# A change to a kernel

A Trainium2 kernel in raw Bass. Each change is traced through the code before it is run; then its result is given, and at the end why.

## The inputs

From the reference program:

~~~python
D_MODEL = 1024
BATCH = 1
SEQ = 1024
DEPTH = 1
DEC_BATCH = 8
DEC_SEQ = 8
PAST_LEN = 1024
PAGE_SIZE = 128
N_META = 16
HEAD_DIM = 64
N_HEADS_A = 8
N_HEADS_B = 8
N_IDX_HEADS = 8
IDX_DIM = 64
TOP_K_MAX = 256
Q_BLOCK = 128
ROPE_THETA = 10000.0
D_FF = 2816
CONV_W = 3
RMS_EPS = 1e-6
WIDTH_A = N_HEADS_A * HEAD_DIM
WIDTH_B = N_HEADS_B * HEAD_DIM
SPLIT_SIZES = (WIDTH_A, WIDTH_A, WIDTH_A, N_IDX_HEADS * IDX_DIM, IDX_DIM, N_IDX_HEADS,
               WIDTH_B, WIDTH_B, WIDTH_B, D_MODEL, D_MODEL)
IN_WIDTH = sum(SPLIT_SIZES)
kernel_name = 'hybrid_dsa_stickbreaking_convffn_step'
_drawn_inputs = setup_inputs
def setup_inputs(seed: int = 0) -> dict:
    key = jax.random.key(seed)
    ks = jax.random.split(key, 24)
    n_pages = PAST_LEN // PAGE_SIZE
    n_phys = (DEC_BATCH * n_pages * 5) // 4
    nrm = lambda k, shape, scale: jax.random.normal(k, shape, jnp.float32) * scale
    page_table = jax.random.permutation(ks[8], n_phys)[:DEC_BATCH * n_pages]
    page_table = page_table.reshape(DEC_BATCH, n_pages).astype(jnp.int32)
    return {
        'x_prompt': nrm(ks[0], (BATCH, SEQ, D_MODEL), 1.0),
        'x_sample': nrm(ks[1], (DEC_BATCH, DEC_SEQ, D_MODEL), 1.0),
        'cache_k_a': nrm(ks[2], (DEPTH, n_phys, PAGE_SIZE, N_HEADS_A, HEAD_DIM), 1.0),
        'cache_v_a': nrm(ks[3], (DEPTH, n_phys, PAGE_SIZE, N_HEADS_A, HEAD_DIM), 1.0),
        'cache_k_idx': nrm(ks[4], (DEPTH, n_phys, PAGE_SIZE, IDX_DIM), 1.0),
        'cache_k_b': nrm(ks[5], (DEPTH, n_phys, PAGE_SIZE, N_HEADS_B, HEAD_DIM), 1.0),
        'cache_v_b': nrm(ks[6], (DEPTH, n_phys, PAGE_SIZE, N_HEADS_B, HEAD_DIM), 1.0),
        'state_conv': nrm(ks[7], (DEPTH, DEC_BATCH, CONV_W - 1, D_FF), 1.0),
        'page_table': page_table,
        'meta_tokens': nrm(ks[9], (N_META, D_MODEL), 1.0),
        'g_attn': 1.0 + nrm(ks[10], (DEPTH, D_MODEL), 0.02),
        'w_in': nrm(ks[11], (DEPTH, D_MODEL, IN_WIDTH), D_MODEL ** -0.5),
        'w_branch_a': nrm(ks[12], (DEPTH, WIDTH_A, D_MODEL), WIDTH_A ** -0.5),
        'w_branch_b': nrm(ks[13], (DEPTH, WIDTH_B, D_MODEL), WIDTH_B ** -0.5),
        'w_o': nrm(ks[14], (DEPTH, D_MODEL, D_MODEL), D_MODEL ** -0.5),
        'g_ffn': 1.0 + nrm(ks[15], (DEPTH, D_MODEL), 0.02),
        'w_up': nrm(ks[16], (DEPTH, D_MODEL, 2 * D_FF), D_MODEL ** -0.5),
        'conv_w': nrm(ks[17], (DEPTH, CONV_W, D_FF), CONV_W ** -0.5),
        'conv_b': nrm(ks[18], (DEPTH, D_FF), 0.02),
        'w_down': nrm(ks[19], (DEPTH, D_FF, D_MODEL), D_FF ** -0.5),
        'g_final': 1.0 + nrm(ks[20], (D_MODEL,), 0.02),
    }
def setup_inputs(seed=0):
    import zlib
    import numpy as np
    out = dict(_drawn_inputs(seed))
    spreads = {}
    factors = {'g_attn': 2.88, 'g_ffn': 2.851, 'conv_b': 5.402, 'g_final': 2.923}
    for name, (base, spread) in spreads.items():
        noise = np.random.default_rng([zlib.crc32(name.encode()), seed]).standard_normal(out[name].shape)
        drawn = base * np.exp(spread * noise) if base else spread * noise
        out[name] = jnp.asarray(drawn.astype(out[name].dtype))
    for name, factor in factors.items():
        out[name] = (out[name] * factor).astype(out[name].dtype)
    return out
~~~

## The kernel

This version passes the check below. Parts that the changes do not touch are left out, as marked.

~~~python
from contextlib import ExitStack, contextmanager
import numpy as np
import concourse.bass as bass
import concourse.mybir as mybir
F32 = mybir.dt.float32
F32R = mybir.dt.float32r
BF16 = mybir.dt.bfloat16
I32 = mybir.dt.int32
ALU = mybir.AluOpType
ACT = mybir.ActivationFunctionType
AX = mybir.AxisListType
P = 128
# ... lines 13 to 16 left out
NP_ROWS = META + SEQ
NB, NQ = 8, 8
# ... lines 19 to 22 left out
HD = 64
PAIRS = HEADS // 2
# ... lines 25 to 29 left out
NT = (NP_ROWS + P - 1) // P
# ... lines 31 to 35 left out
SK = PAST + NQ
# ... lines 37 to 44 left out
    def __init__(self, sem, n=0):
        self.sem, self.n = sem, n
# ... lines 47 to 49 left out
def tile_rows(t):
    return P if t < NT - 1 else TAIL
def key_width(t):
    return min((t + 1) * P, NP_ROWS)
def chunks(width, size=512):
    return [(a, min(size, width - a)) for a in range(0, width, size)]
def norm_transpose(nc, ctx, tag, load_rows, x_all, sums, gamma, ident, hi, lo, packed, prefetch=None):
    def sb(name, shape, dt=F32):
        return ctx.enter_context(nc.sbuf_tensor(f"{tag}_{name}", shape, dt))
    def sem(name):
        return nc.alloc_semaphore(f"{tag}_{name}")
# ... lines 61 to 69 left out
    rows_in = [sem(f"rows_in{t}") for t in range(NT)] if load_rows is not None else None
    gain_in, squared, newton, rooted, normed = (sem("gain_in"), sem("squared"), sem("newton"), sem("rooted"),
                                                sem("normed"))
    turns, hi_out, lo_out = sem("turns"), sem("hi_out"), sem("lo_out")
# ... lines 74 to 161 left out
def projections(nc, ctx, w_in, cos, sin, hi, lo, w_raw, raw_in, proj):
    def sb(name, shape, dt=F32):
        return ctx.enter_context(nc.sbuf_tensor(f"pr_{name}", shape, dt))
    def sem(name):
        return nc.alloc_semaphore(f"pr_{name}")
# ... lines 167 to 201 left out
    with nc.Block() as block:
# ... lines 203 to 248 left out
        def _(dve):
# ... lines 250 to 258 left out
            def rotary(k, v, t, width, turned):
# ... lines 260 to 271 left out
                half = HD // 2
# ... lines 273 to 310 left out
class Steps:
    def __init__(self, sem, per, unit=1):
        self.sem, self.per, self.unit = sem, per, unit
    def credit(self, engine):
        engine.sem_inc(self.sem, self.per * self.unit)
    def at(self, i, n):
        return self.per * self.unit * i + (self.per + n + 1) * self.unit
def wait_apart(engine, *waits):
    values = [steps.at(i, n) for steps, i, n in waits]
    if not isinstance(waits[0][1], int):
        values = [engine.to_reg(v) for v in values]
    engine.wait_ge(waits[0][0].sem, 1)
    for (steps, _, _), value in zip(waits, values):
        engine.wait_ge(steps.sem, value)
def last_user(n, ring, per):
    return n - ring if n >= ring else max(x for x in range(per) if x % ring == n % ring) - per
def sample_index(nc, ctx, proj, cache, pages, sel8, ident, scores_out):
    def sb(name, shape, dt=F32):
        return ctx.enter_context(nc.sbuf_tensor(f"si_{name}", shape, dt))
    def sem(name):
        return nc.alloc_semaphore(f"si_{name}")
    CH = chunks(SK, SK // 3)
    NC = len(CH)
# ... lines 334 to 350 left out
    numbers_in, rows_in, padded = sem("numbers_in"), sem("rows_in"), sem("padded")
# ... lines 352 to 355 left out
    turns = Steps(sem("turns"), 2)
    turned_out = Steps(sem("turned_out"), 2)
    dotted = Steps(sem("dotted"), 2 * NC)
# ... lines 359 to 361 left out
    masked = Steps(sem("masked"), 2)
# ... lines 363 to 511 left out
def prompt_index(nc, ctx, proj, sample_scores, ident, scores):
    def sb(name, shape, dt=F32):
        return ctx.enter_context(nc.sbuf_tensor(f"pi_{name}", shape, dt))
    def sem(name):
        return nc.alloc_semaphore(f"pi_{name}")
    UNITS = [(t, hh) for t in INDEX_TILES for hh in range(2)]
    DOTS = [(2 * k + hh, hh, t, a, n) for k, t in enumerate(INDEX_TILES) for a, n in chunks(key_width(t))
            for hh in range(2)]
    NU, ND, RING, NR = len(UNITS), len(DOTS), 6, 4
# ... lines 521 to 530 left out
    keys_in, weights_in, rows_in = sem("keys_in"), sem("weights_in"), sem("rows_in")
# ... lines 532 to 534 left out
    turns = Steps(sem("turns"), len(GROUPS))
    q_out = Steps(sem("q_out"), len(GROUPS))
    dotted = Steps(sem("dotted"), ND)
# ... lines 538 to 540 left out
    with nc.Block() as block:
        @block.sync
        def _(sp):
# ... lines 544 to 546 left out
            with sp.Fori(0, PAIRS) as i:
                sp.wait_ge(turns.sem, turns.at(i, -1))
                sp.dma_start(q_rows[:], tiled[:, :, bass.ds(O_QI + P * i, P)]).then_inc(rows_in, 16)
# ... lines 550 to 564 left out
        def _(pe):
# ... lines 566 to 574 left out
            with pe.Fori(0, PAIRS) as i:
                pe.wait_ge(rows_in, 16 * i + 16)
                for g, (t0, n) in enumerate(GROUPS):
                    pe.wait_ge(q_out.sem, q_out.at(i, last_user(g, 2, len(GROUPS))))
# ... lines 579 to 581 left out
                for c, (u, hh, t, a, n) in enumerate(DOTS):
                    if hh == 0:
                        pe.wait_ge(q_out.sem, q_out.at(i, t // 4))
                        pe.wait_ge(relued.sem, relued.at(i, last_user(c + 1, RING, ND)))
                    own = slice(hh * HD, (hh + 1) * HD)
                    pe.matmul(dots[c % RING][:, 0:n], q_t[own, t * P:(t + 1) * P], k_t[own, a:a + n],
                              start=True, stop=True).then_inc(dotted.sem, 1)
        @block.scalar
        def _(act):
            for x in (q_out, relued):
                x.credit(act)
            for g, (t0, n) in enumerate(GROUPS):
                act.wait_ge(keys_turned, g + 1)
                act.activation(k_t[:, t0 * P:(t0 + n) * P], dots[g][:, 0:n * P], ACT.Copy).then_inc(keys_out, 1)
            with act.Fori(0, PAIRS) as i:
                act.wait_ge(dotted.sem, dotted.at(i, -1))
# ... lines 598 to 601 left out
                for c, (u, hh, t, a, n) in enumerate(DOTS):
                    act.wait_ge(dotted.sem, dotted.at(i, c))
                    if a == 0:
                        act.wait_ge(added.sem, added.at(i, last_user(u, NR, NU)))
# ... lines 606 to 609 left out
        def _(dve):
            added.credit(dve)
            dve.wait_ge(weights_in, 16)
            dve.tensor_scalar(w_rows[:], w_in_rows[:], HEADS ** -0.5, None, ALU.mult).then_inc(scaled, 1)
# ... lines 614 to 616 left out
            with dve.Fori(0, PAIRS) as i:
                for u, (t, hh) in enumerate(UNITS):
# ... lines 619 to 621 left out
                    dve.scalar_tensor_tensor(scores[0:r, t, 0:w], relu[u % NR][0:r, 0:w],
                                             w_rows[0:r, t, bass.ds(2 * i + hh, 1)], scores[0:r, t, 0:w],
                                             ALU.mult, ALU.add).then_inc(added.sem, 1)
class Bisection:
    BITS, TURNS = 31, PAIRS
# ... lines 627 to 630 left out
        def sb(name, dt=F32):
            return ctx.enter_context(nc.sbuf_tensor(f"bi_{name}", [P, n], dt))
# ... lines 633 to 644 left out
    def begin(self, dve):
# ... lines 646 to 657 left out
        dve.tensor_scalar(self.one[:], self.pos[:], -1.0, 1.0, ALU.mult, ALU.add).then_inc(self.begun, 1)
        dve.wait_ge(self.begun, 4)
    def part(self, dve, i, n, parts):
        steps, tiles = self.steps, len(INDEX_TILES)
        for x in range(n * self.PER * tiles // parts, (n + 1) * self.PER * tiles // parts):
# ... lines 663 to 666 left out
            if j == 0:
# ... lines 668 to 670 left out
                dve.tensor_tensor(self.thr[:], self.cand[:].bitcast(F32), self.sign[:],
                                  ALU.mult).then_inc(steps.sem, 1)
# ... lines 673 to 682 left out
def top_k(nc, ctx, search, masks, sample_mask):
    def sb(name, shape, dt=F32):
        return ctx.enter_context(nc.sbuf_tensor(f"tk_{name}", shape, dt))
    def sem(name):
        return nc.alloc_semaphore(f"tk_{name}")
# ... lines 688 to 704 left out
    def vector(dve):
# ... lines 706 to 719 left out
        dve.tensor_tensor(thr[:], search.cand[:].bitcast(F32), search.sign[:], ALU.mult).then_inc(ended, 1)
# ... lines 721 to 725 left out
        dve.tensor_scalar(need[:], search.count[:], -1.0, float(TOPK), ALU.mult, ALU.add).then_inc(ended, 1)
        n = 4
        for j, t in enumerate(INDEX_TILES):
# ... lines 729 to 735 left out
            dve.scalar_tensor_tensor(rk, rk, need[:, j:j + 1], eq, ALU.is_le, ALU.mult).then_inc(ended, 1)
# ... lines 737 to 739 left out
            dve.tensor_scalar(masks[:, t, 0:w], eq, -1.0, -NEG, ALU.add, ALU.mult).then_inc(ended, 1)
# ... lines 741 to 746 left out
QW = 384
# ... lines 748 to 752 left out
def stick(nc, ctx, proj, ident, search, out_t):
    def sb(name, shape, dt=F32):
        return ctx.enter_context(nc.sbuf_tensor(f"st_{name}", shape, dt))
    def sem(name):
        return nc.alloc_semaphore(f"st_{name}")
    UNITS = []
    for g, (g0, g1) in enumerate(Q_GROUPS):
        top = (g1 - 1) // P
        for kt in range(top, -1, -1):
            q0 = max(kt * P, g0)
            UNITS.append((g, kt, q0, g1 - q0, kt == top, kt == 0, kt * P >= g0))
    NU, NG, R = len(UNITS), len(Q_GROUPS), 3
# ... lines 765 to 770 left out
    v_rows = sb("v_rows", [P, NT, P])
# ... lines 772 to 775 left out
    prob = [sb(f"prob{b}", [P, 2, QW]) for b in range(R)]
# ... lines 777 to 781 left out
    rows_in, v_in = sem("rows_in"), sem("v_in")
    const_made = sem("const_made")
    turns = Steps(sem("turns"), 2)
# ... lines 785 to 793 left out
    powered = Steps(sem("powered"), NU)
    prob_cut = Steps(sem("prob_cut"), len(DIAG))
    used = Steps(sem("used"), NU)
    o_out = Steps(sem("o_out"), NG)
# ... lines 798 to 801 left out
    with nc.Block() as block:
        @block.sync
        def _(sp):
            def load_rows(i):
                sp.dma_start(q_rows[:], tiled[:, :, bass.ds(O_QB + P * i, P)]).then_inc(rows_in, 16)
                sp.dma_start(k_rows[:], tiled[:, :, bass.ds(O_KB + P * i, P)]).then_inc(rows_in, 16)
            def body(i, last):
                sp.wait_ge(used.sem, used.at(i, -1))
                sp.dma_start(v_rows[:], tiled[:, :, bass.ds(O_VB + P * i, P)]).then_inc(v_in, 16)
# ... lines 811 to 813 left out
                for g, (g0, g1) in enumerate(Q_GROUPS):
                    sp.wait_ge(o_out.sem, o_out.at(i, g))
# ... lines 816 to 824 left out
        def _(pool):
# ... lines 826 to 830 left out
            for x in (soft_cut, prob_cut, summed, cleared):
                x.credit(pool)
            def cut(tile, kt):
                r = tile_rows(kt)
# ... lines 835 to 837 left out
            with pool.Fori(0, PAIRS) as i:
                def add_up(m):
                    g, kt, q0, w, first, last, diag = UNITS[m]
                    r, at, end = tile_rows(kt), q0 - Q_GROUPS[g][0], Q_GROUPS[g][1] - Q_GROUPS[g][0]
# ... lines 842 to 857 left out
                for n in range(NU + LAG):
# ... lines 859 to 864 left out
                    if m in diag_no:
                        wait_apart(pool, (powered, i, m))
                        cut(prob[m % R], UNITS[m][1]).then_inc(prob_cut.sem, 1)
        @block.tensor
        def _(pe):
            for x in (turns, scored, completed, used):
                x.credit(pe)
            pe.wait_ge(const_made, 3)
            def score(i, n):
                g, kt, q0, w, first, last, diag = UNITS[n]
                wait_apart(pe, (powered, i, last_user(n, R, NU)))
                for hh in range(2):
                    own = slice(hh * HD, (hh + 1) * HD)
                    ins = pe.matmul(z[n % R][:, hh, 0:w], k_t[own, kt * P:(kt + 1) * P], q_t[own, q0:q0 + w],
                                    start=True, stop=True)
                ins.then_inc(scored.sem, 1)
            def complete(i, n):
                g, kt, q0, w, first, last, diag = UNITS[n]
                r = tile_rows(kt)
# ... lines 884 to 899 left out
            def use(i, n):
                g, kt, q0, w, first, last, diag = UNITS[n]
                r = tile_rows(kt)
                if diag:
                    pe.wait_ge(prob_cut.sem, prob_cut.at(i, diag_no[n]))
                else:
                    pe.wait_ge(powered.sem, powered.at(i, n))
                if first:
                    pe.wait_ge(o_out.sem, o_out.at(i, last_user(g, 2, NG)))
                at = q0 - Q_GROUPS[g][0]
                for hh in range(2):
                    own = slice(hh * HD, (hh + 1) * HD)
                    ins = pe.matmul(o[g % 2][own, at:at + w], v_rows[0:r, kt, own], prob[n % R][0:r, hh, 0:w],
                                    start=first, stop=True, skip_group_check=True)
                ins.then_inc(used.sem, 1)
            with pe.Fori(0, PAIRS) as i:
                pe.wait_ge(rows_in, 32 * i + 32)
                pe.wait_ge(powered.sem, powered.at(i, -1))
                for rows, turn in ((q_rows, 0), (k_rows, 1)):
                    for t in range(NT):
                        bank = z[2 * turn][:, t // 4, :] if t < 8 else z[1][:, turn, :]
                        ins = pe.transpose(bank[:, (t % 4) * P:(t % 4 + 1) * P], rows[:, t, :], ident[:])
# ... lines 922 to 924 left out
                for n in range(NU + USE_LAG):
# ... lines 926 to 929 left out
                    if n == USE_LAG:
                        pe.wait_ge(v_in, 16 * i + 16)
# ... lines 932 to 934 left out
        def _(act):
            for x in (q_out, logged, powered):
                x.credit(act)
            load_exp_ln(nc, act)
            with act.Fori(0, PAIRS) as i:
                act.wait_ge(turns.sem, turns.at(i, 0))
                act.activation(q_t[:, 0:8 * P].rearrange("p (a n) -> p a n", a=2), z[0][:], ACT.Copy,
                               scale=HD ** -0.5)
                act.activation(q_t[:, 8 * P:9 * P], z[1][:, 0, 0:P], ACT.Copy,
                               scale=HD ** -0.5).then_inc(q_out.sem, 1)
                for n in range(NU + LAG):
                    if n < NU:
                        g, kt, q0, w = UNITS[n][:4]
                        r = tile_rows(kt)
                        x = low[n % R][0:r, :, 0:w]
                        act.wait_ge(scored.sem, scored.at(i, n))
                        act.wait_ge(softened.sem, softened.at(i, last_user(n, R, NU)))
# ... lines 952 to 956 left out
                    if n >= LAG:
                        m = n - LAG
                        g, kt, q0, w = UNITS[m][:4]
                        r = tile_rows(kt)
                        act.wait_ge(completed.sem, completed.at(i, m))
                        act.wait_ge(used.sem, used.at(i, last_user(m, R, NU)))
                        act.activation(prob[m % R][0:r, :, 0:w], z[m % R][0:r, :, 0:w],
                                       ACT.Exp).then_inc(powered.sem, 1)
        @block.vector
        def _(dve):
            for x in (k_out, softened, o_out):
                x.credit(dve)
            for b in range(NG):
                stored[b].credit(dve)
            search.begin(dve)
            with dve.Fori(0, PAIRS) as i:
# ... lines 973 to 975 left out
                def evacuate(g):
                    g0, g1 = Q_GROUPS[g]
                    dve.wait_ge(used.sem, used.at(i, LAST[g]))
                    dve.wait_ge(stored[g].sem, stored[g].at(i, -1))
                    dve.tensor_copy(staged[g][:, 0:g1 - g0], o[g % 2][:, 0:g1 - g0]).then_inc(o_out.sem, 1)
                def soften(m):
                    g, kt, q0, w = UNITS[m][:4]
                    r = tile_rows(kt)
                    dve.wait_ge(logged.sem, logged.at(i, 3 * m + 2))
                    before = last_user(m, R, NU)
# ... lines 986 to 990 left out
                for n in range(NU):
                    soften(n)
                    search.part(dve, i, n, NU + 2)
                    if n - 4 in LAST:
                        evacuate(LAST.index(n - 4))
                search.part(dve, i, NU, NU + 2)
                evacuate(NG - 1)
                search.part(dve, i, NU + 1, NU + 2)
def sparse(nc, ctx, proj, ident, masks, masking, out_t):
    def sb(name, shape, dt=F32):
        return ctx.enter_context(nc.sbuf_tensor(f"sp_{name}", shape, dt))
    def sem(name):
        return nc.alloc_semaphore(f"sp_{name}")
    NS, NTB, R = 4, 2, 3
    DOTS = [(t, c, a, w, hh) for t in range(NT) for c, (a, w) in enumerate(chunks(key_width(t))) for hh in range(2)]
    TURNS = [(t, hh, k0, min(4, t + 1 - k0)) for t in range(NT) for hh in range(2) for k0 in range(0, t + 1, 4)]
    dots_of = [[c for c, d in enumerate(DOTS) if d[0] == t] for t in range(NT)]
    turns_of = [[c for c, d in enumerate(TURNS) if d[0] == t] for t in range(NT)]
    assert NT % R == 0
    q_rows, k_rows, v_rows = sb("q_rows", [P, NT, P]), sb("k_rows", [P, NT, P]), sb("v_rows", [P, NT, P])
    q_t, k_t = sb("q_t", [P, ROWS]), sb("k_t", [P, ROWS])
    prob = [[sb(f"prob{b}_{hh}", [P, NP_ROWS]) for hh in range(2)] for b in range(R)]
    prob_t = [[sb(f"prob_t{b}_{hh}", [P, NT, P]) for hh in range(2)] for b in range(2)]
    top = [sb(f"top{b}", [P, 2, 4]) for b in range(R)]
# ... lines 1015 to 1025 stand in the diff
    masked = Steps(sem("masked"), len(DOTS))
# ... lines 1027 to 1033 stand in the diff
    o_out = Steps(sem("o_out"), NT)
    stored = Steps(sem("stored"), 1, 16)
    tiled = proj.rearrange("(t p) n -> p t n", p=P)
    QK = [("q", 0, 4), ("k", 0, 4), ("q", 4, 4), ("k", 4, 4), ("both", 8, 1)]
    def half(hh):
        return slice(hh * HD, (hh + 1) * HD)
    with nc.Block() as block:
        @block.sync
        def _(sp):
            stored.credit(sp)
            def load_rows(i):
                sp.dma_start(q_rows[:], tiled[:, :, bass.ds(O_QA + P * i, P)]).then_inc(rows_in, 16)
                sp.dma_start(k_rows[:], tiled[:, :, bass.ds(O_KA + P * i, P)]).then_inc(rows_in, 16)
            def body(i, last):
                sp.wait_ge(used.sem, used.at(i, -1))
                sp.dma_start(v_rows[:], tiled[:, :, bass.ds(O_VA + P * i, P)]).then_inc(v_in, 16)
                if not last:
                    sp.wait_ge(qk_turned.sem, qk_turned.at(i, 4))
                    load_rows(i + 1)
                sp.wait_ge(o_out.sem, o_out.at(i, NT - 1))
                sp.dma_start(out_t[bass.ds(i, 1), :, 0:NP_ROWS].rearrange("a p n -> p (a n)"),
                             o_all[:, 0:NP_ROWS]).then_inc(stored.sem, 16)
            load_rows(0)
            with sp.Fori(0, PAIRS - 1) as i:
                body(i, False)
            body(PAIRS - 1, True)
            masking[1](sp)
            sp.wait_ge(stored.sem, stored.at(PAIRS - 1, 0))
# ... lines 1062 to 1071 stand in the diff
                    a, w, hh = DOTS[c][2:]
                    if hh == 0:
                        pe.wait_ge(qk_out.sem, qk_out.at(i, 4 if t == 0 else max(2 * (t // 4) + (t < NT - 1), 4 * (a > 0))))
                        pe.wait_ge(masked.sem, masked.at(i, last_user(c + 1, NS, len(DOTS))))
                    pe.matmul(dots[c % NS][:, 0:w], q_t[half(hh), t * P:(t + 1) * P], k_t[half(hh), a:a + w],
                              start=True, stop=True).then_inc(dotted.sem, 1)
            def turn(i, t):
# ... lines 1079 to 1091 stand in the diff
                pe.wait_ge(o_out.sem, o_out.at(i, last_user(t, 2, NT)))
# ... lines 1093 to 1099 stand in the diff
                pe.wait_ge(rows_in, 32 * i + 32)
                pe.wait_ge(masked.sem, masked.at(i, -1))
                pe.wait_ge(turns_out.sem, turns_out.at(i, -1))
                for b, (what, t0, n) in enumerate(QK):
                    for t in range(t0, t0 + n):
                        for k, rows in enumerate([q_rows, k_rows] if what == "both"
                                                 else [q_rows if what == "q" else k_rows]):
                            at = (t - t0 + k) * P
                            ins = pe.transpose(banks[b][:, at:at + P], rows[:, t, :], ident[:])
                    ins.then_inc(qk_turned.sem, 1)
                for n in range(NT + 3):
                    if n < NT:
                        score(i, n)
                    if 2 <= n < NT + 2:
                        turn(i, n - 2)
# ... lines 1115 to 1120 stand in the diff
            for x in (qk_out, powered, turns_out):
                x.credit(act)
            banks = [x[:] for x in dots] + [turned[0][:].rearrange("p a n -> p (a n)")]
            with act.Fori(0, PAIRS) as i:
                for b, (what, t0, n) in enumerate(QK):
                    act.wait_ge(qk_turned.sem, qk_turned.at(i, b))
                    at = slice(t0 * P, (t0 + n) * P)
                    if what in ("q", "both"):
                        ins = act.activation(q_t[:, at], banks[b][:, 0:n * P], ACT.Copy, scale=HD ** -0.5)
                    if what in ("k", "both"):
                        from_k = P if what == "both" else 0
                        ins = act.activation(k_t[:, at], banks[b][:, from_k:from_k + n * P], ACT.Copy)
                    ins.then_inc(qk_out.sem, 1)
                for n in range(NT + 2):
                    if 1 <= n <= NT:
                        t = n - 1
                        r, w = tile_rows(t), key_width(t)
                        act.wait_ge(lowest.sem, lowest.at(i, t))
                        act.wait_ge(parted.sem, parted.at(i, last_user(t, R, NT)))
                        for hh in range(2):
                            x = prob[t % R][hh][0:r, 0:w]
                            act.activation(x, x, ACT.Exp, bias=low[t % R][0:r, hh:hh + 1],
                                           accum_out=total[t % R][0:r, hh:hh + 1]).then_inc(powered.sem, 1)
                    if n >= 2:
                        t = n - 2
                        r = tile_rows(t)
                        act.wait_ge(used.sem, used.at(i, last_user(t, 2, NT)))
                        for c in turns_of[t]:
                            hh, k0, m = TURNS[c][1:]
                            w = tile_rows(k0)
                            act.wait_ge(turns.sem, turns.at(i, c))
                            act.activation(prob_t[t % 2][hh][0:w, k0:k0 + m, 0:r], turned[c % NTB][0:w, 0:m, 0:r],
# ... lines 1153 to 1159 stand in the diff
                def evacuate(t):
                    dve.wait_ge(used.sem, used.at(i, t))
# ... lines 1162 to 1168 stand in the diff
                        r = tile_rows(t)
                        dve.wait_ge(turns.sem, turns.at(i, turns_of[t - R][-1] if t >= R
                                                        else turns_of[t - R][-1] - len(TURNS)))
                        dve.wait_ge(lowest.sem, lowest.at(i, last_user(t, R, NT)))
                        for c in dots_of[t]:
                            k, a, w, hh = DOTS[c][1:]
                            wait_apart(dve, (dotted, i, c))
                            dve.tensor_tensor_reduce(prob[t % R][hh][0:r, a:a + w], dots[c % NS][0:r, 0:w],
                                                     masks[0:r, t, a:a + w], 1.0, LEAST, ALU.add, ALU.max,
                                                     top[t % R][0:r, hh, k:k + 1]).then_inc(masked.sem, 1)
                        dve.wait_ge(masked.sem, masked.at(i, dots_of[t][-1]))
                        dve.wait_ge(powered.sem, powered.at(i, last_user(2 * t + 1, 2 * R, 2 * NT)))
                        dve.tensor_reduce(low[t % R][0:r, :], top[t % R][0:r, :, 0:len(dots_of[t]) // 2], AX.X, ALU.max,
# ... lines 1182 to 1195 stand in the diff
                    evacuate(t)
def sample_attn(nc, ctx, proj, caches, pages, own2, spread, mine, strict, forbid, ident, sample_mask, out_ts,
                next_weights, next_place, next_in):
    def sb(name, shape, dt=F32):
        return ctx.enter_context(nc.sbuf_tensor(f"sa_{name}", shape, dt))
    def sem(name):
        return nc.alloc_semaphore(f"sa_{name}")
    A, B = 0, 1
    COLS = (O_QA, O_KA, O_VA), (O_QB, O_KB, O_VB)
    NU, RING = NB, 3
    HALVES = 2 * NU
    QUAD = P // PAIRS
    IN_HALF = 16 * PAGES
    page_no = sb("page_no", [1, NB * PAGES], I32)
    q_rows = [sb(f"q_rows{b}", [P, NB // 2, HD]) for b in range(2)]
    q_t = [[sb(f"q_t{b}_{s}", [P, NB // 2, PAIRS, QUAD]) for s in range(2)] for b in range(2)]
    masks = sb("masks", [P, NB // 2, SK], BF16)
    new_keys = [sb(f"new_keys{b}", [NB * NQ, WB]) for b in range(2)]
    new_keys_t = [sb(f"new_keys_t{b}", [P, PAIRS, NB * NQ]) for b in range(2)]
    new_values = [sb(f"new_values{b}", [P, WB]) for b in range(2)]
# ... lines 1216 to 1218 left out
    prob = [sb(f"prob{b}", [P, SK]) for b in range(2)]
# ... lines 1220 to 1225 left out
    top, low, total, part = (sb(n, [P, 1]) for n in ("top", "low", "total", "part"))
    all_out = [sb(f"all_out{b}", [P, PAIRS, NB * NQ]) for b in range(2)]
    z = [ctx.enter_context(nc.psum_tensor(f"sa_z{b}", [P, 3, 512], F32)) for b in range(2)]
    turned = [ctx.enter_context(nc.psum_tensor(f"sa_turned{k}", [P, 512], F32)) for k in range(2)]
    numbers_in, rows_in, masks_in, stored = sem("numbers_in"), sem("rows_in"), sem("masks_in"), sem("stored")
# ... lines 1231 to 1233 left out
    turns = [sem(f"turns{k}") for k in range(2)]
    emptied = [sem(f"emptied{k}") for k in range(2)]
    dotted, masked, logged, softened, log_a = (sem("dotted"), sem("masked"), sem("logged"), sem("softened"),
                                               sem("log_a"))
    powered, shared, new_spread, new_turned, new_out = (sem("powered"), sem("shared"), sem("new_spread"),
# ... lines 1239 to 1253 left out
    with nc.Block() as block:
# ... lines 1255 to 1290 left out
        def _(pool):
# ... lines 1292 to 1296 left out
            pool.wait_ge(rows_in, 16 * (2 * 2 * HEADS + 4))
            for b in range(2):
                for i in range(NB // 2):
                    ins = pool.tensor_tensor(q_wide[b][:, i, :, :], q_rows[b][:, i:i + 1, :].to_broadcast([P, 2, HD]),
                                             own2[:, :, None].to_broadcast([P, 2, HD]), ALU.mult)
                ins.then_inc(widened, 1)
            for u in range(NU):
                b = u % 2
                pool.wait_ge(powered, u + 1)
                if u:
                    pool.wait_ge(new_turned, u)
                pool.tensor_tensor(prob_new[:], prob[b][:, None, PAST:SK].to_broadcast([P, NB, NQ]),
                                   mine[:, u // 2, :, None].to_broadcast([P, NB, NQ]), ALU.mult).then_inc(new_spread, 1)
        @block.tensor
        def _(pe):
            def turn(h, j):
# ... lines 1313 to 1316 left out
                for p in range(PAIRS):
                    ins = pe.transpose(turned[g % 2][:, cols(p)], keys[h % RING][:, j, cols(p)], ident[:])
                ins.then_inc(turns[g % 2], 1)
            def score(h, c):
# ... lines 1321 to 1335 left out
                ins.then_inc(dotted, 1)
            def turn_probs(u):
                b = u % 2
                pe.wait_ge(powered, u + 1)
                for k in range(2):
                    g = prob_group(u, k)
                    pe.wait_ge(emptied[k], g // 2)
                    for j in range(4):
                        ins = pe.transpose(turned[k][:, cols(j)], prob[b][:, cols(4 * k + j)], ident[:])
                    ins.then_inc(turns[k], 1)
                pe.wait_ge(new_spread, u + 1)
                pe.transpose(z[b][0:NB * NQ, 2, P:2 * P], prob_new[:].rearrange("p s q -> p (s q)"),
                             ident[:]).then_inc(new_turned, 1)
# ... lines 1349 to 1365 left out
            def sum_heads(u):
                b = u % 2
                pe.wait_ge(own_kept, u + 1)
                pe.matmul(z[b][:, 1, 0:NB * NQ], own[:].rearrange("p a d -> p (a d)"), spread[:], start=True,
                          stop=True).then_inc(summed, 1)
            pe.wait_ge(zeroed, 2)
            for b in range(2):
                pe.wait_ge(widened, b + 1)
                for i in range(NB // 2):
                    ins = pe.transpose(turned[b][:, cols(i)], q_wide[b][:, i, :, :].rearrange("p a d -> p (a d)"), ident[:])
                ins.then_inc(turns[b], 1)
            for b in range(2):
                pe.wait_ge(emptied[b], 1)
                for p in range(PAIRS):
                    ins = pe.transpose(turned[b][:, p * NB * NQ:(p + 1) * NB * NQ], new_keys[b][:, cols(p)],
                                       ident[0:NB * NQ, 0:NB * NQ])
# ... lines 1382 to 1405 left out
        def empty_page(engine, copy, h, j):
            g, c = page_group(h, j), j // 4
            engine.wait_ge(turns[g % 2], g // 2 + 1)
            if j % 4 < 2 and h:
                engine.wait_ge(dotted, 2 * h + c - 1)
# ... lines 1411 to 1422 left out
        def _(act):
            for b in range(2):
                for p in range(PAIRS):
                    for s in range(2):
                        for hh in range(2):
                            at, col = p * QUAD + s * 16 + hh * NQ, COLS[b][0] + (2 * p + hh) * HD
                            act.dma_start(q_rows[b][at:at + NQ, :, :], sample_rows[:, col:col + HD]
                                          .rearrange("(i s q) d -> q i s d", s=2, q=NQ)[:, :, s, :]).then_inc(rows_in, 16)
                act.dma_start(new_keys[b][:], sample_rows[:, COLS[b][1]:COLS[b][1] + WB]).then_inc(rows_in, 16)
                act.dma_start(new_values[b][0:NB * NQ, :], sample_rows[:, COLS[b][2]:COLS[b][2] + WB]).then_inc(rows_in, 16)
# ... lines 1433 to 1451 left out
            def log_b(u, n):
                k = 3 * (u // 2) + n
                if n == 0:
                    act.wait_ge(dotted, 4 * u + 4)
# ... lines 1456 to 1464 left out
            def power(u):
                if u % 2 == A:
                    act.wait_ge(masked, u + 2)
                    act.activation(prob[A][:], prob[A][:], ACT.Exp, bias=low[:], accum_out=total[:]).then_inc(powered, 1)
                else:
                    act.wait_ge(log_a, 2 * (u // 2) + 2)
                    act.activation(prob[B][:], prob[B][:], ACT.Exp).then_inc(powered, 1)
# ... lines 1472 to 1513 left out
        def _(dve):
# ... lines 1515 to 1530 left out
            def mask(u):
                dve.wait_ge(dotted, 4 * u + 4)
                if u >= 2:
                    dve.wait_ge(new_turned, u - 1)
                dve.tensor_tensor_reduce(prob[A][:], flat(A), masks[:, u // 2, :], 1.0, LEAST, ALU.add, ALU.max,
                                         top[:]).then_inc(masked, 1)
                dve.wait_ge(masked, u + 1)
                dve.tensor_scalar(low[:], top[:], -1.0, None, ALU.mult).then_inc(masked, 1)
            def soften(u):
# ... lines 1540 to 1543 left out
                dve.tensor_tensor(soft[:, PAST:SK], soft[:, PAST:SK], strict[:], ALU.mult).then_inc(softened, 1)
# ... lines 1545 to 1549 left out
            def subtract(u):
# ... lines 1551 to 1554 left out
                dve.tensor_tensor(prob[B][:], flat(B), least[:], ALU.subtract).then_inc(log_a, 1)
                dve.wait_ge(log_a, 2 * (u // 2) + 1)
                dve.tensor_tensor(prob[B][:, PAST:SK], prob[B][:, PAST:SK], forbid[:], ALU.add).then_inc(log_a, 1)
            def keep_own(u):
# ... lines 1559 to 1563 left out
                if u % 2 == A:
                    dve.wait_ge(powered, u + 1)
                    dve.reciprocal(part[:], total[:]).then_inc(shared, 1)
                    dve.wait_ge(shared, u // 2 + 1)
                    dve.scalar_tensor_tensor(own[:], of, part[:], mask, ALU.mult, ALU.mult).then_inc(own_kept, 1)
                else:
                    dve.tensor_tensor(own[:], of, mask, ALU.mult).then_inc(own_kept, 1)
# ... lines 1571 to 1598 left out
    def sb(name, shape, dt=F32):
        return ctx.enter_context(nc.sbuf_tensor(f"me_{name}", shape, dt))
    def sem(name):
        return nc.alloc_semaphore(f"me_{name}")
# ... lines 1603 to 1613 left out
    turns, hi_out, lo_out = sem("turns"), sem("hi_out"), sem("lo_out")
# ... lines 1615 to 1729 left out
    def sb(name, shape, dt=F32):
        return ctx.enter_context(nc.sbuf_tensor(f"wo_{name}", shape, dt))
    def sem(name):
        return nc.alloc_semaphore(f"wo_{name}")
# ... lines 1734 to 1788 left out
def ffn(nc, ctx, w_up, w_down, conv_w, conv_b, state, hi, lo, x_all, sums, conv_out):
    def sb(name, shape, dt=F32):
        return ctx.enter_context(nc.sbuf_tensor(f"ff_{name}", shape, dt))
    def sem(name):
        return nc.alloc_semaphore(f"ff_{name}")
    NG, W = 3, PACKED // 3
    assert NG * W == PACKED
    UP_RING, DOWN_RING = 4, 4
    ND = 2 * NT
# ... lines 1798 to 1835 left out
    with nc.Block() as block:
# ... lines 1837 to 1864 left out
        def _(pe):
            def product(k, parity):
                pe.wait_ge(up_lo_made, k + 1)
                for u in range(2 * NG):
                    half, group = u // NG, u % NG
# ... lines 1870 to 1879 left out
            def product_down(k, parity):
                pe.wait_ge(g_lo_made, k + 1)
                pe.wait_ge(down_lo_made, k + 1)
                for v in range(ND):
                    t, half = v // 2, v % 2
# ... lines 1885 to 1948 left out
        def _(dve):
# ... lines 1950 to 1967 left out
            def add_down(k, parity):
                for v in range(ND):
                    t, half = v // 2, v % 2
# ... lines 1971 to 2013 left out
    def sb(name, shape, dt=F32):
        return ctx.enter_context(nc.sbuf_tensor(f"no_{name}", shape, dt))
    def sem(name):
        return nc.alloc_semaphore(f"no_{name}")
# ... lines 2018 to 2129 left out
def kernel(**inputs):
# ... lines 2131 to 2138 left out
    before = np.arange(NQ)[None] < query[:, None]
    place = np.arange(NB * NQ)
    spread = ((pair[:, None] == place[None] // 16) & (odd[:, None] == place[None] // NQ % 2)
# ... lines 2142 to 2181 left out
~~~

## The check

Each version is built for the chip and then run in the instruction-level simulator with its race detector on. The run must end, and the outputs must be finite and agree with the reference within bounds. A version can fail by a data race, a semaphore race, a deadlock, NaN or inf, wrong values, a read of memory that it has not written, or a refusal by the build. The simulator fills memory that was never written with NaN and refuses most reads of bytes that still belong to an earlier tile. The race detector takes semaphore waits and drains, with what follows from them, as order. Queue order serves between TensorE's matmuls and transposes, except in the row-tile case below; on another engine it does not order a compute instruction's write after an earlier compute instruction's read, whatever the distance. It also counts as data races, when nothing orders them, two engines on one PSUM bank and 32-partition quadrant, reads included; two matmuls from different row tiles of one tiling mode into one bank and quadrant; and two Pool instructions in which different Q7 cores both read or both write the same 16 partitions, the cores being counted from each operand's start partition. A wait on an engine's compute instruction covers its earlier compute instructions. Most reads of SBUF or PSUM bytes last written under another tensor's name are refused, padding included.

## Change 1, to the kernel above

~~~diff
--- before.py
+++ after.py
@@ -1015,11 +1015,14 @@
     low = [sb(f"low{b}", [P, 2]) for b in range(R)]
     total = [sb(f"total{b}", [P, 2]) for b in range(R)]
     part = [sb(f"part{b}", [P, 2]) for b in range(R)]
+    shares = [sb(f"shares{b}", [P, 2, P]) for b in range(2)]
+    by_column = [sb(f"by_column{b}", [P, P]) for b in range(2)]
+    ones = sb("ones", [P, HD])
     o_all = sb("o_all", [P, ROWS])
     dots = [ctx.enter_context(nc.psum_tensor(f"sp_dots{b}", [P, 512], F32)) for b in range(NS)]
     turned = [ctx.enter_context(nc.psum_tensor(f"sp_turned{b}", [P, 4, P], F32)) for b in range(NTB)]
-    o = [ctx.enter_context(nc.psum_tensor(f"sp_o{b}", [P, P], F32)) for b in range(2)]
-    rows_in, v_in = sem("rows_in"), sem("v_in")
+    o = [ctx.enter_context(nc.psum_tensor(f"sp_o{b}", [P, 2, P], F32)) for b in range(2)]
+    rows_in, v_in, ones_made = sem("rows_in"), sem("v_in"), sem("ones_made")
     qk_turned = Steps(sem("qk_turned"), 5)
     qk_out = Steps(sem("qk_out"), 5)
     dotted = Steps(sem("dotted"), len(DOTS))
@@ -1027,7 +1030,9 @@
     lowest = Steps(sem("lowest"), NT)
     powered = Steps(sem("powered"), 2 * NT)
     parted = Steps(sem("parted"), NT)
-    shared = Steps(sem("shared"), 2 * NT)
+    shared = Steps(sem("shared"), NT)
+    spread = Steps(sem("spread"), NT)
+    spread_out = Steps(sem("spread_out"), NT)
     turns = Steps(sem("turns"), len(TURNS))
     turns_out = Steps(sem("turns_out"), len(TURNS))
     used = Steps(sem("used"), NT)
@@ -1062,10 +1067,21 @@
         @block.gpsimd
         def _(pool):
             masking[0](pool)
+            pool.memset(ones[:], 1.0).then_inc(ones_made, 1)
+            shared.credit(pool)
+            with pool.Fori(0, PAIRS) as i:
+                for t in range(NT):
+                    r = tile_rows(t)
+                    wait_apart(pool, (parted, i, t), (spread, i, last_user(t, 2, NT)))
+                    for hh in range(2):
+                        ins = pool.tensor_scalar(shares[t % 2][0:r, hh, 0:r], ident[0:r, 0:r], part[t % R][0:r, hh:hh + 1],
+                                                 None, ALU.mult)
+                    ins.then_inc(shared.sem, 1)
         @block.tensor
         def _(pe):
-            for x in (qk_turned, dotted, turns, used):
+            for x in (qk_turned, dotted, turns, spread, used):
                 x.credit(pe)
+            pe.wait_ge(ones_made, 1)
             banks = [x[:] for x in dots] + [turned[0][:].rearrange("p a n -> p (a n)")]
             def score(i, t):
                 for c in dots_of[t]:
@@ -1079,13 +1095,20 @@
                 r = tile_rows(t)
                 for c in turns_of[t]:
                     hh, k0, n = TURNS[c][1:]
-                    wait_apart(pe, (shared, i, 2 * t + hh), (turns_out, i, last_user(c, NTB, len(TURNS))))
+                    wait_apart(pe, (powered, i, 2 * t + hh), (turns_out, i, last_user(c, NTB, len(TURNS))))
                     for j in range(n):
                         kt = k0 + j
                         w = tile_rows(kt)
                         ins = pe.transpose(turned[c % NTB][0:w, j, 0:r], prob[t % R][hh][0:r, kt * P:kt * P + w],
                                            ident[0:r, 0:r])
                     ins.then_inc(turns.sem, 1)
+            def spread_shares(i, t):
+                r = tile_rows(t)
+                wait_apart(pe, (shared, i, t), (o_out, i, last_user(t, 2, NT)))
+                for hh in range(2):
+                    ins = pe.matmul(o[t % 2][half(hh), 1, 0:r], ones[0:r, :], shares[t % 2][0:r, hh, 0:r],
+                                    start=True, stop=True)
+                ins.then_inc(spread.sem, 1)
             def use(i, t):
                 r = tile_rows(t)
                 pe.wait_ge(turns_out.sem, turns_out.at(i, turns_of[t][-1]))
@@ -1093,7 +1116,7 @@
                 for kt in range(t + 1):
                     w = tile_rows(kt)
                     for hh in range(2):
-                        ins = pe.matmul(o[t % 2][half(hh), 0:r], v_rows[0:w, kt, half(hh)],
+                        ins = pe.matmul(o[t % 2][half(hh), 0, 0:r], v_rows[0:w, kt, half(hh)],
                                         prob_t[t % 2][hh][0:w, kt, 0:r], start=kt == 0, stop=kt == t)
                 ins.then_inc(used.sem, 1)
             with pe.Fori(0, PAIRS) as i:
@@ -1115,6 +1138,7 @@
                     if n == 2:
                         pe.wait_ge(v_in, 16 * i + 16)
                     if n >= 3:
+                        spread_shares(i, n - 3)
                         use(i, n - 3)
         @block.scalar
         def _(act):
@@ -1153,7 +1177,7 @@
                                            ACT.Copy).then_inc(turns_out.sem, 1)
         @block.vector
         def _(dve):
-            for x in (masked, lowest, parted, shared, o_out):
+            for x in (masked, lowest, parted, spread_out, o_out):
                 x.credit(dve)
             masking[2](dve)
             with dve.Fori(0, PAIRS) as i:
@@ -1162,7 +1186,10 @@
                     if t == 0:
                         dve.wait_ge(stored.sem, stored.at(i, -1))
                     r = tile_rows(t)
-                    dve.tensor_copy(o_all[:, t * P:t * P + r], o[t % 2][:, 0:r]).then_inc(o_out.sem, 1)
+                    dve.tensor_copy(by_column[t % 2][:, 0:r], o[t % 2][:, 1, 0:r]).then_inc(spread_out.sem, 1)
+                    dve.wait_ge(spread_out.sem, spread_out.at(i, t))
+                    dve.tensor_tensor(o_all[:, t * P:t * P + r], o[t % 2][:, 0, 0:r], by_column[t % 2][:, 0:r],
+                                      ALU.mult).then_inc(o_out.sem, 1)
                 for n in range(NT + 1):
                     if n < NT:
                         t = n
@@ -1182,14 +1209,10 @@
                                           negate=True).then_inc(lowest.sem, 1)
                     if n >= 1:
                         t = n - 1
-                        r, w = tile_rows(t), key_width(t)
+                        r = tile_rows(t)
                         dve.wait_ge(powered.sem, powered.at(i, 2 * t + 1))
-                        dve.wait_ge(shared.sem, shared.at(i, last_user(2 * t + 1, 2 * R, 2 * NT)))
+                        dve.wait_ge(shared.sem, shared.at(i, last_user(t, R, NT)))
                         dve.reciprocal(part[t % R][0:r, :], total[t % R][0:r, :]).then_inc(parted.sem, 1)
-                        dve.wait_ge(parted.sem, parted.at(i, t))
-                        for hh in range(2):
-                            x = prob[t % R][hh][0:r, 0:w]
-                            dve.tensor_scalar(x, x, part[t % R][0:r, hh:hh + 1], None, ALU.mult).then_inc(shared.sem, 1)
                     if n >= 4:
                         evacuate(n - 4)
                 for t in range(NT + 1 - 4, NT):
~~~

### Trace

1. The diff, hunk by hunk.
   - Allocation: adds `shares` (2 × [128,2,128], 2 KiB per partition), `by_column` (2 × [128,128], 1 KiB) and `ones` ([128,64], 256 B). `o` grows from [P,P] to [P,2,P], which is 1 KiB. Adds semaphore `ones_made`.
   - Steps: `shared` drops from 18 to 9 per trip; `spread` and `spread_out` are new, 9 each.
   - Pool: memset of `ones`, a credit to `shared`, and a loop writing `ident * part` into `shares[t % 2]`.
   - PE: credits `spread`, waits for `ones_made`, `turn` waits on `powered` instead of `shared`, new `spread_shares` writes slot 1 of `o`, and `use` writes slot 0. The main loop calls `spread_shares(n-3)` before `use(n-3)`.
   - DVE: credits `spread_out` instead of `shared`. `evacuate` copies slot 1 to `by_column`, then multiplies slot 0 by it. The normalising multiply on `prob` and its `parted` self-wait go; the `shared` wait is re-indexed.

2. Sizes. NP_ROWS is 1040, so NT = 9 and the tail tile has 16 rows. SBUF growth is about 3.3 KiB; the total cannot be formed from the printed lines. For PSUM, `dots` takes four banks and `turned` two. Can the two `o` tensors share a bank? Before the change `use(t+1)` and `evacuate(t)` were unordered on the two `o` tensors, and that version passes, so they sit in separate banks. At 1 KiB each still fits its bank.

3. Arithmetic of the spread. `pe.matmul(o[t % 2][half(hh), 1, 0:r], ones[0:r, :], shares[t % 2][0:r, hh, 0:r], ...)` gives, for each of 64 output partitions and column n, the sum over k of ident[k,n]·part[k,hh], which is part[n,hh]. Output [64,r] matches stationary [r,64] and moving [r,r]. Slot 0 holds the unnormalised Σ exp·v with head hh on `half(hh)`, so the product with slot 1 is the old result. The tail works with r = 16.

4. Does `use`, with `start=kt == 0`, destroy slot 1 in the same bank? The Trainium skill's PSUM page says first_mm clears written bits over the bank and quadrants, not data, and the other bytes stay readable. The four transposes packed into one `turned` bank and read together already depend on that. Accumulation in slot 0 starts after the spread matmuls, which come earlier on the same queue, so no start falls in the middle of its group. Each head clears only its own two quadrants. All these matmuls start at row 0, so no two row tiles of one mode meet.

5. Counters. `at(i,n)` is 9i + 9 + n + 1 after a credit of 9. For `spread`, t = 0 in trip 0 uses `last_user(0,2,9)` = -1, value 9, met by the credit; t = 1 gives -2, value 8; t = 2 gives 0, value 10. In trip 1, t = 0 asks 18, meaning tile 8 of trip 0, which held slot 0. For `shared` on DVE, `last_user(0,3,9)` is -3, value 9i+7, which is tile 6 of the trip before, the right user of `part[0]`. Each of these semaphores has one incrementing engine, and its credit is issued by that same engine: Pool for `shared`, PE for `spread`, DVE for `spread_out`. No wait can be met by another engine's increment.

6. Pool hazards. `part[t % R]` is read after `parted` t. DVE overwrites it at t+3 after `shared` t. `shares[t % 2]` is overwritten after `spread` t-2, and PE had waited for `shared` t-2 before that, so write after write is ordered too. Only the second head's instruction increments, but a wait covers earlier ones on the engine. All operands start at partition 0, so each Q7 core keeps its own 16 partitions. Operands are SBUF only: GpSimd touches no PSUM. `ones` is fully written before PE passes `pe.wait_ge(ones_made, 1)`.

7. Removed order: does `turn` read `prob` safely? ACT writes it in place with Exp and increments `powered` per head; the wait is `(powered, i, 2 * t + hh)`. For t = 4, head 1, that is index 9, the second activation of tile 4. DVE rewrites `prob[t % R]` after the last turn of t-3, whose wait chain includes both Exps. `turned[0]` also carries the q/k transposes; ACT's copy of that bank precedes tile 0's Exp on ACT, so `powered` 0 covers it.

8. `total`: ACT's write at t+3 waits `parted` t, whose increment is on the reciprocal that reads it. That reciprocal waits for both Exps through `powered` 2t+1. `low` keeps its printed `powered` wait.

9. `evacuate`. `used` t covers the earlier spread on PE. The multiply reads `by_column` after `spread_out.at(i, t)`, so the same-engine read after write is waited for. DVE queue order does not order a later write after a read; does `tensor_copy` at t+2 overwrite `by_column` too early? It waits `used` t+2, and PE had waited `o_out` t, incremented by the multiply that read the buffer. That chain closes it. The same `o_out` wait protects both `o` slots against `spread_shares(t+2)`, including any bank conflict, because the wait now precedes the first write of the bank. The multiply has one PSUM input and one SBUF input, which is legal.

10. Deadlock, middle trip n = 6 on PE: `score(6)`, `turn(4)`, `spread_shares(3)`, `use(3)`. `spread_shares(3)` needs `shared` 3, from `parted` 3 (DVE iteration 4) and `spread` 1 (PE iteration 4). It also needs `o_out` 1, from DVE iteration 5, which needs scores of tile 5, turns of tile 2 (PE iteration 4), `powered` of tile 4 and `used` 1 (PE iteration 4). `powered` of tile 4 is in ACT iteration 5, before that iteration's turn copies, and needs `parted` 1. All lie behind. `score(6)` needs DVE iteration 5 finished, with `shared` 2 for its reciprocal: `parted` 2 and `spread` 0, both done.

11. Ends. In the first trips, n = 3 runs `spread_shares(0)` with credited waits. In the tail, PE n = 11 needs `o_out` 6; DVE evacuates 6, 7, 8 after its loop, and `used` 6 came at PE n = 9. No cycle there. `masking[0](pool)` now stands before `ones_made` and its lines are left out. DVE's `masking[2]` already runs before its loop, so PE's wait adds a cycle only if Pool's masking needs something from PE or the late SP code; nothing printed shows that.

12. Other new reads. `by_column[:, 0:r]` is written on all 128 partitions before its read. `shares[0:r, hh, 0:r]` is written over the same region it is read from. `w`, removed in the DVE reciprocal branch, is not used there afterwards. Total is at least about 1 because of the maximum shift, so the reciprocal is finite.

13. Weighing. No fault was found. The riskiest new access is slot 1 of `o` sharing a bank with the accumulating slot 0 and read after the start; the order spread, use, `used`, with data kept on a bit clear, closes it. What is left is unseen: the space total, the semaphore total and the masking lines. The forecast is a pass.

Verdict before the run: it passes the check (chance of passing: 87 in 100).

### Result

The version passed the check. It also gave the right result on a Trainium2 chip.

## Why change 1 passed

A near version failed with a data race:

~~~text
PsumBankConflict: PSUM bank conflict (core 0): Activation READ(sp_o0) and the earlier PE WRITE(sp_o0) both use PSUM bank 6, partitions 0-31, and nothing orders them: the earlier instruction is PE instruction #3600 and engine Activation is only synchronized with PE instructions through #3599.
Prior Instruction I-7016 :  PE Matmult wait:S[sp_o_out]>=R[PE_tmp_7007] out=[dt.float32@sp_o0_set:[[256, 64], [1, 128]]] in=[dt.float32@sp_prob_t0_0_set:[[1152, 128], [1, 128]], dt.float32@sp_v_rows_set:[[1152, 128], [1, 64]]] start_tensor_calc=True stop_tensor_calc=True tile_size=(128, 64) tile_position=(0, 0) 
[cut]
~~~

From that version to this one (the hunks that bear on the fault; 3 others are left out):

~~~diff
--- before.py
+++ after.py
@@ -1176,14 +1176,7 @@
                             act.activation(prob_t[t % 2][hh][0:w, k0:k0 + m, 0:r], turned[c % NTB][0:w, 0:m, 0:r],
                                            ACT.Copy).then_inc(turns_out.sem, 1)
-                    if n >= 3:
-                        t = n - 3
-                        r = tile_rows(t)
-                        act.wait_ge(spread.sem, spread.at(i, t))
-                        act.wait_ge(o_out.sem, o_out.at(i, last_user(t, 2, NT)))
-                        act.activation(by_column[t % 2][:, 0:r], o[t % 2][:, 1, 0:r],
-                                       ACT.Copy).then_inc(spread_out.sem, 1)
         @block.vector
         def _(dve):
-            for x in (masked, lowest, parted, o_out):
+            for x in (masked, lowest, parted, spread_out, o_out):
                 x.credit(dve)
             masking[2](dve)
@@ -1193,6 +1186,7 @@
                     if t == 0:
                         dve.wait_ge(stored.sem, stored.at(i, -1))
+                    r = tile_rows(t)
+                    dve.tensor_copy(by_column[t % 2][:, 0:r], o[t % 2][:, 1, 0:r]).then_inc(spread_out.sem, 1)
                     dve.wait_ge(spread_out.sem, spread_out.at(i, t))
-                    r = tile_rows(t)
                     dve.tensor_tensor(o_all[:, t * P:t * P + r], o[t % 2][:, 0, 0:r], by_column[t % 2][:, 0:r],
                                       ALU.mult).then_inc(o_out.sem, 1)
~~~

The easiest place to break was slot 1 of `o`: it shares a PSUM bank with slot 0, which `use` fills right after `spread_shares`. In this version DVE reads slot 1 inside `evacuate`, after `dve.wait_ge(used.sem, used.at(i, t))`. `used` is incremented by the last matmul of `use(t)`, so every PE write of tile t to that bank, spread and accumulation, is finished. The other direction is closed by `wait_apart(pe, (shared, i, t), (o_out, i, last_user(t, 2, NT)))`, which now stands before the first write of the bank: `o_out` comes from the multiply, behind the `spread_out` wait that follows the copy.

In the near version ACT read slot 1 after `act.wait_ge(spread.sem, spread.at(i, t))`. That covers the spread matmuls only. PE went straight on to `use`, and the message names that pair: an Activation read of `sp_o0` against a matmul on `sp_prob_t0_0` and `sp_v_rows`, bank 6, with ACT synchronized only through PE #3599. Slots 0 and 1 are different bytes, but the checker's statement and the PSUM skill page both count two engines by bank and 32-partition quadrant. That page reports the collision as a hardware error. The near version on a chip: not run.

The trace in hindsight. Steps 9 and 13 decided it: the `used` wait before the read and the `o_out` wait before the first write. Step 10 is partly false. "score(6) needs DVE iteration 5 finished": its waits on `masked` reach only tile 5's dots, which precede that iteration's reciprocal and `evacuate(1)`. "with `shared` 2 for its reciprocal": iteration 5 handles tile 4, and `last_user(4, 3, 9)` is 1, so it needs `shared` 1, resting on `parted` 1 and on `spread` of tile 7 in the trip before. Step 11's "with credited waits" holds only for the `o_out` wait, and only in the first trip: `(shared, i, 0)` asks 9i + 10, above the credit of 9, so it waits for Pool's tile 0 of that trip. The conclusion of no cycle stands. The space total and Pool's masking lines in steps 2 and 11 were left out; the pass settles that they fit and do not block.

To carry over. When a new result is packed into a PSUM bank that matmuls still fill, check that its reader on another engine waits for the last PE write to that bank and quadrant, and not only for the write of the bytes it reads, unless the later PE writes there wait for the reader.
